# A change to a kernel

A Trainium2 kernel in raw Bass. Each change is traced through the code before it is run; then its result is given, and at the end why.

## The inputs

From the reference program:

~~~python
D_MODEL = 1024
BATCH = 1
SEQ = 512
DEPTH = 1
CHUNK = 64
POOL_WINDOWS = (2, 4, 8, 16)
POOL_GROUPS = len(POOL_WINDOWS)
D_POOL = D_MODEL // 2
POOL_GC = D_POOL // POOL_GROUPS
RWKV_HEAD = 64
D_RWKV = D_MODEL
RWKV_HEADS = D_RWKV // RWKV_HEAD
D_DECAY_LORA = 64
D_AAA_LORA = 64
D_GATE_LORA = 160
D_FF = 4 * D_MODEL
N_BRANCH = 2
D_SHIFTED = 3 * D_RWKV + D_DECAY_LORA + D_AAA_LORA + D_GATE_LORA
D_IN = D_POOL + D_SHIFTED + N_BRANCH * D_MODEL
SHIFT_SPLITS = (D_RWKV, 2 * D_RWKV, 3 * D_RWKV, 3 * D_RWKV + D_DECAY_LORA,
                3 * D_RWKV + D_DECAY_LORA + D_AAA_LORA)
ALPHA = (2 * DEPTH) ** 0.25
BETA = (8 * DEPTH) ** -0.25
LN_EPS = 1e-5
GN_EPS = 64e-5
kernel_name = "hybrid_pool_rwkv7_adaln_deepnorm"
_drawn_inputs = setup_inputs
def setup_inputs(seed: int = 0) -> dict:
    key = jax.random.key(seed)
    ks = jax.random.split(key, 28)
    L = DEPTH
    def nrm(k, shape, scale):
        return jax.random.normal(k, shape, jnp.float32) * scale
    return {
        "x": nrm(ks[0], (BATCH, SEQ, D_MODEL), 1.0),
        "c": nrm(ks[1], (BATCH, D_MODEL), 1.0),
        "w_ada": nrm(ks[2], (L, D_MODEL, 6 * D_MODEL), 0.5 * D_MODEL ** -0.5),
        "b_ada": nrm(ks[3], (L, 6 * D_MODEL), 0.02),
        "w_in": nrm(ks[4], (L, D_MODEL, D_IN), D_MODEL ** -0.5),
        "mu_shift": jax.random.uniform(ks[5], (L, D_SHIFTED), jnp.float32),
        "pool_mix": nrm(ks[6], (L, POOL_GROUPS, POOL_GC, POOL_GC), POOL_GC ** -0.5),
        "pool_scale": 1.0 + nrm(ks[7], (L, D_POOL), 0.1),
        "w_pool_up": nrm(ks[8], (L, D_POOL, D_MODEL), D_POOL ** -0.5),
        "w0": jax.random.uniform(ks[9], (L, D_RWKV), jnp.float32, -4.0, 1.0),
        "w_decay_up": nrm(ks[10], (L, D_DECAY_LORA, D_RWKV), 0.5 * D_DECAY_LORA ** -0.5),
        "a0": nrm(ks[11], (L, D_RWKV), 0.5),
        "w_aaa_up": nrm(ks[12], (L, D_AAA_LORA, D_RWKV), 0.5 * D_AAA_LORA ** -0.5),
        "w_gate_up": nrm(ks[13], (L, D_GATE_LORA, D_RWKV), D_GATE_LORA ** -0.5),
        "k_k": 0.85 + nrm(ks[14], (L, D_RWKV), 0.05),
        "k_a": 1.0 + nrm(ks[15], (L, D_RWKV), 0.05),
        "r_k": nrm(ks[16], (L, RWKV_HEADS, RWKV_HEAD), 0.1),
        "gn_g": 1.0 + nrm(ks[17], (L, D_RWKV), 0.05),
        "gn_b": nrm(ks[18], (L, D_RWKV), 0.02),
        "w_rwkv_up": nrm(ks[19], (L, D_RWKV, D_MODEL), D_RWKV ** -0.5),
        "w_out": nrm(ks[20], (L, D_MODEL, D_MODEL), BETA * D_MODEL ** -0.5),
        "ln1_g": 1.0 + nrm(ks[21], (L, D_MODEL), 0.05),
        "ln1_b": nrm(ks[22], (L, D_MODEL), 0.02),
        "w_ff1": nrm(ks[23], (L, D_MODEL, D_FF), D_MODEL ** -0.5),
        "w_ff2": nrm(ks[24], (L, D_FF, D_MODEL), BETA * D_FF ** -0.5),
        "ln2_g": 1.0 + nrm(ks[25], (L, D_MODEL), 0.05),
        "ln2_b": nrm(ks[26], (L, D_MODEL), 0.02),
    }
def setup_inputs(seed=0):
    import zlib
    import numpy as np
    out = dict(_drawn_inputs(seed))
    spreads = {}
    factors = {'w_decay_up': 5.059,
     'k_k': 8.0,
     'k_a': 5.424,
     'gn_g': 7.825,
     'gn_b': 28.394,
     'ln1_b': 2.713,
     'ln2_b': 2.806,
     'pool_scale': 3.348}
    for name, (base, spread) in spreads.items():
        noise = np.random.default_rng([zlib.crc32(name.encode()), seed]).standard_normal(out[name].shape)
        drawn = base * np.exp(spread * noise) if base else spread * noise
        out[name] = __import__('jax').numpy.asarray(drawn.astype(out[name].dtype))
    for name, factor in factors.items():
        out[name] = (out[name] * factor).astype(out[name].dtype)
    return out
~~~

## The kernel

This version passes the check below. Parts that the changes do not touch are left out, as marked.

~~~python
import itertools
from contextlib import ExitStack
import concourse.bass as bass
from concourse import mybir
P = 128
ALU = mybir.AluOpType
ACT = mybir.ActivationFunctionType
AX_X = mybir.AxisListType.X
F32 = mybir.dt.float32
F32R = mybir.dt.float32r
def build(nc, x, c, w_ada, b_ada, w_in, mu_shift, pool_mix, pool_scale, w_pool_up, w0, w_decay_up, a0,
          w_aaa_up, w_gate_up, k_k, k_a, r_k, gn_g, gn_b, w_rwkv_up, w_out, ln1_g, ln1_b, w_ff1, w_ff2,
          ln2_g, ln2_b, out):
    S, D = x.shape[1], x.shape[2]
    KT = D // P
    TB = S // P
    H = r_k.shape[1]
    N = r_k.shape[2]
    PAIRS = H * N // P
    C = 64
# ... lines 21 to 36 left out
    with ctx:
# ... lines 38 to 43 left out
        def sem(name):
            if name not in sems:
                sems[name] = ctx.enter_context(nc.semaphore(name))
            return sems[name]
        xrows, res = same_place(("xrows", [P, TB, D], F32), ("res", [P, KT, S], F32))
# ... lines 49 to 51 left out
        h2_hi, = same_place(("h2_hi", [P, KT, S], F32R))
        y = sb("y", [P, KT, S])
        RING = 2
        w_raw = [sb(f"w_raw{s}", [P, KT, P]) for s in range(RING)]
        w_hi = [sb(f"w_hi{s}", [P, KT, P], F32R) for s in range(RING)]
        w_lo = [sb(f"w_lo{s}", [P, KT, P], F32R) for s in range(RING)]
# ... lines 58 to 72 left out
        ident = sb("ident", [P, P])
# ... lines 74 to 82 left out
        mod = sb("mod", [P, 48])
# ... lines 84 to 112 left out
        h2_lo, = same_place(("h2_lo", [P, KT, S], F32R))
# ... lines 114 to 128 left out
        mix_hi, mix_lo = sb("mix_hi", [P, KT, S], F32R), sb("mix_lo", [P, KT, S], F32R)
        small = sb("small", [P, 64])
        stat = sb("stat", [P, 2 * TB, 6])
        b_low = [ctx.enter_context(nc.psum_tensor(f"bank{b}", [P, 512], F32)) for b in range(2)]
        pset = [ctx.enter_context(nc.psum_tensor(f"set{s}", [P, 2, 512], F32)) for s in range(3)]
        bank = [b_low[0][:, :], b_low[1][:, :]] + [pset[b // 2][:, b % 2, :] for b in range(6)]
# ... lines 135 to 140 left out
        def h2_f32(f):
            return (t2[:, :], t3[:, :], left[:, 0, :], left[:, 1, :])[f % 4]
# ... lines 143 to 155 left out
        def by_half(t, rows=slice(0, P)):
            return Q[rows, t * BPT:(t + 1) * BPT, :].rearrange("p (h g c) v -> p g h (c v)", h=2, g=2)
        def one_g(t, g, rows=slice(0, P)):
# ... lines 159 to 201 left out
        def wait_set_free(eng, name, it):
# ... lines 203 to 216 left out
            elif prev == "mod":
# ... lines 218 to 249 left out
        K_UP = len(srcs)
# ... lines 251 to 260 left out
            plan((K_RU, K_PU), n, ups(n))
        K_OUT = len(srcs)
        NOUT = KT
        srcs += [None] * NOUT
        K_FF = len(srcs)
        DFF = w_ff1.shape[2]
        NU = DFF // (4 * P)
# ... lines 268 to 274 stand in the diff
        def slot_of(k):
            if k < K_UP:
                return k % 2
            if k < K_FF:
                return (2, 0, 1)[(k - K_UP) % 3]
            return SLOT[k - K_FF]
        ring_raws = itertools.cycle((0, 1, 2))
        def raw_slot_of(k):
            if k < K_UP:
                return k % 2
            if srcs[k] is not None:
                return next(ring_raws) if k < K_FF else CHUNK_RAW[k - K_FF]
            return 3 + (k - K_OUT) % 3 if k < K_FF else FORM_RAW[FORMS[k - K_FORM]]
        raw_of = [raw_slot_of(k) for k in range(len(srcs))]
        before, seen = [], {}
        for k in range(len(srcs)):
            before.append(seen.get(slot_of(k)))
            seen[slot_of(k)] = k
# ... lines 293 to 334 left out
        for g, at in enumerate(((2, 3), (4, 5, 7), (8, 9, 10, 11), (12, 13, 14, 15, 16))):
# ... lines 336 to 338 left out
        def col(idx, rows=P):
            return params[0:rows, idx:idx + 1]
        def der(idx, rows=P):
            return derived[0:rows, idx:idx + 1]
# ... lines 343 to 347 left out
        def part_of(k, buf):
            return cut_to(k, buf[slot_of(k)])
        def two_by(tile):
            return tile[:, :, :].rearrange("p k n -> p (k n)").rearrange("p (i f) -> p i f", i=2)
        def load_chunk(sp, k):
            if raw_before[k] is not None:
                sp.wait_ge(sem("lo_ready"), raw_before[k] + 1)
            if raw_of[k] == 7:
                sp.wait_ge(sem("w_used"), K_PU[KT - 1] + 1)
            sp.dma_start(raw_part(k), srcs[k]).then_inc(sem(f"w_in{raw_of[k]}"), 16)
        LAST_FORM = dict(B11="T2", B12="T3", B21="T4", B22="B22")
        def load_out(sp, o):
            z, at = o // 4, o % 4
            if o >= 3:
                sp.wait_ge(sem("lo_ready"), K_OUT + o - 3 + 1)
            src = w_out[0, 2 * P * at:2 * P * (at + 1), z * S:(z + 1) * S].rearrange("(i p) f -> p i f", p=P)
            sp.dma_start(two_by(w_raw[3 + o % 3]), src).then_inc(sem(f"w_in{3 + o % 3}"), 16)
        def load_quarter(sp, u, name):
# ... lines 366 to 370 left out
            elif name == "B22":
                sp.wait_ge(sem("w_used"), K_PU[KT - 1] + 1)
            else:
                sp.wait_ge(sem("lo_ready"), K_OUT + {"B11": 6, "B12": 7, "B21": 5}[name] + 1)
            src = w_ff2[0, (4 * u + 2 * i) * P:(4 * u + 2 * i + 2) * P, z * S:(z + 1) * S].rearrange("(i p) f -> p i f", p=P)
            sp.dma_start(two_by(w_raw[raw]), src).then_inc(sem(f"w_in{raw}"), 16)
# ... lines 377 to 381 left out
        OUT_BANKS = ((4, 5, 0, 1), (2, 3, 6, 7))
# ... lines 383 to 385 left out
        def lup_next(sp, n):
            for q in range(2):
                if n >= 1:
                    wait_made(sp, f"lora{q}", n - 2)
                cols = slice((2 * n + q) * P, (2 * n + q + 1) * P)
                sp.dma_start(lup[0:DW, q, 0, :], w_decay_up[0, :, cols]).then_inc(sem("lup_in"), 16)
                sp.dma_start(lup[DW:P, q, 0, :], w_aaa_up[0, :, cols]).then_inc(sem("lup_in"), 16)
        def gup_next(sp, n):
            if n >= 1:
                wait_made(sp, "gate", n)
            for q in range(2):
                cols = slice((2 * n + q) * P, (2 * n + q + 1) * P)
# ... lines 398 to 403 stand in the diff
            if m in LO_BY_DVE and (unit or m > 3):
                eng.wait_ge(sem("lo_by_dve"), units * 5 + (5 * unit + m - 3))
            elif unit == 0 and m < 4:
                eng.wait_ge(sem("lo_ready"), K_FF + m + 1)
            elif m < 4:
                eng.wait_ge(sem("lo_ready"), units * 6 + (K_FF + 4 + 6 * (unit - 1) + 4 + m + 1))
            else:
                eng.wait_ge(sem("lo_ready"), units * 6 + (K_FF + 4 + 6 * unit + m - 7 + 1))
        def loop_link(eng, counts, q, per, step):
            base, seen = {name: counts.get(name, 0) for name in per}, {}
            def link(ins, name=None):
                name = name or step
                seen[name] = seen.get(name, 0) + 1
                ins.then_inc(sem(name), 1)
                eng.wait_ge(sem(name), q * per[name] + (base[name] + seen[name]))
# ... lines 419 to 423 left out
        def _(sp):
            def prow(ap):
                return ap.rearrange("o (r f) -> (o r) f", f=P)
            rows = [(0, rows1["b_ada"], prow(b_ada)), (0, rows1["mu"], prow(mu_shift[:, 0:26 * P])), (0, rows1["w0"], prow(w0)),
# ... lines 428 to 432 left out
            for q in range(2 * KT):
# ... lines 434 to 438 left out
                if 2 <= q < 2 + len(rows):
                    tab, at, src = rows[q - 2]
                    sp.dma_start(ptab[at:at + src.shape[0], tab, 0:src.shape[1]], src).then_inc(sem("params_in"), 16)
                sp.dma_start(ada[q % NADA][:, :], w_ada[0, kt * P:(kt + 1) * P, sec * D:(sec + 1) * D]).then_inc(sem(f"ada_in{q % NADA}"), 16)
                if q == KT - 1:
                    for j in range(TB):
                        sp.dma_start(xtok[:, j, :], x[0, j * P:(j + 1) * P, :]).then_inc(sem("x_in"), 16)
            for tab, at, src in rows[2 * KT - 2:]:
# ... lines 447 to 451 left out
            for k in range(RING, K_UP):
# ... lines 453 to 458 left out
            for k in (K_UP, K_UP + 1):
# ... lines 460 to 495 left out
            sp.wait_ge(sem("stored"), 16 * TB)
        @block.gpsimd
        def _(pool):
            counts = {}
            def link(ins, name=None):
                key = name or "pool_step"
                counts[key] = counts.get(key, 0) + 1
                ins.then_inc(sem(key), 1)
                pool.wait_ge(sem(key), counts[key])
# ... lines 505 to 524 left out
            for z in range(2):
                half = slice(z * C, (z + 1) * C)
# ... lines 527 to 541 left out
            def split_lo(k):
                pool.wait_ge(sem("hi_ready"), k + 1)
                link(pool.tensor_tensor(part_of(k, w_lo), raw_part(k), part_of(k, w_hi).bitcast(F32), ALU.subtract), "lo_ready")
            for k in range(2):
                split_lo(k)
            for f in range(1, KT, 2):
                pool.wait_ge(sem("h_f32"), f + 1)
                pool.wait_ge(sem("h_hi_ready"), f + 1)
                link(pool.tensor_tensor(h_lo[:, f, :], hf[f % 4][:, :], h_hi[:, f, :].bitcast(F32), ALU.subtract), "h_lo_by_pool")
            pool.wait_ge(sem("h_lo_by_dve"), KT // 2)
            for k in range(2, 5):
                split_lo(k)
            def over_tokens(dc):
                return dc[:, :, :, :].rearrange("p h g c -> p (h g c)").unsqueeze(2).to_broadcast([P, 16, C])
            def y_low(m):
                pool.wait_ge(sem("y_hi_ready"), m + 1)
                link(pool.tensor_tensor(y_lo[:, m, :], y[:, m, :], y_hi[:, m, :].bitcast(F32), ALU.subtract), "y_lo_ready")
            def slot(it, s):
# ... lines 560 to 573 left out
                if it == QUADS and s in (2, 5):
                    for m in range(s - 2, s + 1):
                        y_low(m)
                if splitting(it, s) is not None:
                    split_lo(splitting(it, s))
            for it in range(-1, QUADS + 1):
                for s in range(SLOTS):
# ... lines 581 to 594 stand in the diff
                pool.wait_ge(sem("hi_ready"), K_FF + m + 1)
                link(pool.tensor_tensor(w_lo[SLOT[m]][:, :, :], w_raw[FORM_RAW[FORMS[m - 4]]][:, :, :], w_hi[SLOT[m]][:, :, :].bitcast(F32),
                                        ALU.subtract), "lo_ready")
            with pool.Fori(0, NU - 1) as q:
                again = loop_link(pool, counts, q, {"lo_ready": 6}, "pool_step")
                for m in (0, 1, 7, 8, 9, 10):
                    pool.wait_ge(sem("hi_ready"), q * PER + (K_FF + PER + m + 1))
                    raw = w_raw[CHUNK_RAW[m] if m < 4 else FORM_RAW[FORMS[m - 4]]]
                    again(pool.tensor_tensor(w_lo[SLOT[m]][:, :, :], raw[:, :, :], w_hi[SLOT[m]][:, :, :].bitcast(F32), ALU.subtract), "lo_ready")
# ... lines 604 to 608 left out
        def _(act):
            counts = {}
            def link(ins, name=None):
                key = name or "act_step"
                counts[key] = counts.get(key, 0) + 1
                ins.then_inc(sem(key), 1)
                act.wait_ge(sem(key), counts[key])
            def split_hi(k):
                if K_OUT <= k < K_FF:
                    act.wait_ge(sem("scaled"), k - K_OUT + 1)
# ... lines 619 to 626 left out
                if before[k] is not None:
                    act.wait_ge(sem("w_used"), before[k] + 1)
                link(act.activation(part_of(k, w_hi), raw_part(k), ACT.Copy), "hi_ready")
                assert counts["hi_ready"] == k + 1
            def shift_first(k, dst, mucol, rows=P):
                act.wait_ge(sem("w_used"), k + 1)
                link(act.activation(dst, in_bank(k)[0:rows, :], ACT.Copy, scale=der(OMM + mucol, rows)), "kept")
            act.dma_start(crow[:, :], c.rearrange("o (r f) -> (o r) f", f=P)).then_inc(sem("c_in"), 16)
            act.wait_ge(sem("c_cols"), 1)
            link(act.activation(derived[:, CS:CS + KT], derived[:, CCOL:CCOL + KT], ACT.Tanh, scale=0.5), "c_tanh")
            for k in range(2):
                split_hi(k)
            for f in range(KT):
                act.wait_ge(sem("h_f32"), f + 1)
                link(act.activation(h_hi[:, f, :], hf[f % 4][:, :], ACT.Copy), "h_hi_ready")
            for k, (dst, mucol, rows) in enumerate(((xwa, 24, P), (xg0, 25, P), (xg1, 26, DG1))):
                shift_first(k, dst[0:rows, :], mucol, rows)
# ... lines 644 to 647 left out
                else:
                    link(act.activation(dst[0:rows, :], dst[0:rows, :], ACT.Tanh, scale=0.5), "lora_act")
            def keep(tile, name, it):
                wait_made(act, name, it)
                link(act.activation(by_half(tile), psum_flat(set_of(name)), ACT.Copy), "act_kept")
# ... lines 653 to 709 left out
            def gate_tanh(n, m):
                k = (K_GP, K_GR)[m][n]
                act.wait_ge(sem("w_used"), k + 1)
# ... lines 713 to 726 left out
            def slot(it, s):
# ... lines 728 to 740 left out
                elif k is not None and k < K_GATE:
                    g = k - NCHUNK
                    act.wait_ge(sem("w_used"), k + 1)
# ... lines 744 to 804 left out
                if tail and s == 13:
# ... lines 806 to 808 left out
                    for q in range(2):
                        m = 2 * (it - 1) + q
                        link(act.activation(y[:, m, :], pset[set_of("yT")][:, q, :], ACT.Identity, scale=col(rows1["gn_g"] + m),
                                            bias=col(P + rows2["gn_b"] + m)), "y_turned")
# ... lines 813 to 840 left out
            def pool_scaled(g):
# ... lines 842 to 844 left out
                link(act.activation(lnv[:, :], bank[4 + g % 2], ACT.Copy, scale=col(P + 8 + g)), "pool_scaled")
                link(act.activation(mp_hi[:, g, :], lnv[:, :], ACT.Copy), "mp_hi_ready")
            def high_raw(link, n):
                i = n % 2
                if n % 4 < 2:
                    link(act.activation(a_hi[:, 0, i, :], left[:, i, 0:S // 2], ACT.Copy), "a_hi")
                else:
                    link(act.activation(a_hi[:, 2:4, i, :], halves(right(n)), ACT.Copy), "a_hi")
            def high_sums(link, n, units=0):
                i = n % 2
                act.wait_ge(sem("a_summed"), units * 4 + (n + 1))
                if n % 4 < 2:
                    link(act.activation(a_hi[:, 1, i, :], a_sum[:, 0, :], ACT.Copy), "a_hi")
                else:
                    link(act.activation(a_hi[:, 4:7, i, :], a_sum[:, 1:4, :], ACT.Copy), "a_hi")
            def mixed_hi(n):
                act.wait_ge(sem("mix_sum"), n + 1)
                link(act.activation(mix_hi[:, n, :], f1[:, :], ACT.Copy), "mixed_hi")
            for m in (PAIRS - 2, PAIRS - 1):
                y_high(m)
            split_hi(K_UP)
# ... lines 866 to 869 left out
            split_hi(K_UP + 1)
            for g in range(2, GP):
                pool_scaled(g)
            split_hi(K_UP + 2)
# ... lines 874 to 876 left out
            for n in range(1, KT):
# ... lines 878 to 882 left out
                if n + 3 == KT - 1:
                    for j in range(TB):
                        act.dma_start(xrows[:, j, :], x[0, j * P:(j + 1) * P, :]).then_inc(sem("x_again"), 16)
                split_hi(K_RU[n] + 3)
                if n == KT - 3:
                    act.wait_ge(sem("x_again"), 16 * TB)
                    for j in range(TB):
                        link(act.activation(xrows[:, j, :], xrows[:, j, :], ACT.Copy, scale=ALPHA), "rows_ready")
                split_hi(K_PU[n] + 3)
                mixed_hi(n)
            link(act.activation(small[:, 57:58], ones_col[:, :], ACT.Copy, scale=LN_EPS))
            link(act.activation(small[:, 56:57], ones_col[:, :], ACT.Sqrt))
            for o in range(3, NOUT):
                split_hi(K_OUT + o)
            for m in range(2):
                split_hi(K_FF + m)
            def root(g, stage):
                act.wait_ge(sem("ln_spread"), 2 * stage + g + 1)
                variances = small[:, 20 + 4 * g:24 + 4 * g].rearrange("p (j two) -> p j two", two=2)[:, :, 1]
                link(act.activation(small[:, 32 + 2 * g:34 + 2 * g], variances, ACT.Sqrt, bias=small[:, 57:58]), "ln_std")
# ... lines 903 to 917 stand in the diff
                act.wait_ge(sem("w_used"), q * PER + (base * PER + K_FF + m + 1))
                link(act.activation(f2[:, :], bank[m][:, :], ACT.Relu), "relu")
                if base:
                    act.wait_ge(sem("a_low"), q * 8 + 8 * base)
                link(act.activation(left[:, m, :] if m < 2 else right(m), f2[:, :], ACT.Square), "hidden_raw")
            for m in range(4):
# ... lines 924 to 927 left out
            for m in range(8, PER):
                split_hi(K_FF + m)
            def split_again(link, m, q, base):
                if m < 4:
                    act.wait_ge(sem(f"w_in{CHUNK_RAW[m]}"), q * 16 + 16 * (uses[K_FF + m] + base))
# ... lines 933 to 938 left out
                act.wait_ge(sem("w_used"), q * PER + (base * PER + K_FF + BEFORE[m] + 1))
                raw = w_raw[CHUNK_RAW[m] if m < 4 else FORM_RAW[FORMS[m - 4]]]
                link(act.activation(w_hi[SLOT[m]][:, :, :], raw[:, :, :], ACT.Copy), "hi_ready")
# ... lines 942 to 956 left out
            def out_tokens(at):
                half, z, first = BACK[at]
                act.wait_ge(sem("turned_back"), at + 1)
                for row in range(2):
                    link(act.activation(xt2[:, 2 * half + row, z * S:(z + 1) * S], bank[first + row], ACT.Copy), "out_tokens")
# ... lines 962 to 965 left out
            link(act.activation(xt2[:, 0, :], xt2[:, 0, :], ACT.Identity, scale=small[:, 36:37], bias=small[:, 40:41]), "first_normed")
            root(1, 1)
        @block.vector
        def _(dve):
            counts = {}
            def link(ins, name=None):
                key = name or "dve_step"
                counts[key] = counts.get(key, 0) + 1
                ins.then_inc(sem(key), 1)
                dve.wait_ge(sem(key), counts[key])
            dve.wait_ge(sem("c_turned"), 1)
            link(dve.tensor_copy(derived[:, CCOL:CCOL + KT], bank[0][:, 2 * P:2 * P + KT]), "c_cols")
# ... lines 978 to 1112 left out
            def slot(it, s):
# ... lines 1114 to 1138 left out
                if s == 2 and tail:
                    cols = slice(8 + 8 * it, 16 + 8 * it)
                    wait_made(dve, "mod", it)
                    link(dve.tensor_tensor(mod[:, cols], pset[set_of("mod")][:, 0, 0:KT], params[:, cols], ALU.add), "mod2")
# ... lines 1143 to 1303 left out
            def low_tile(link, m, unit, units=0):
                dve.wait_ge(sem("hi_ready"), units * PER + (K_FF + PER * unit + m + 1))
# ... lines 1306 to 1327 left out
            def scaled_tile(raw, z, row):
                row = row[:, z * S:(z + 1) * S].unsqueeze(1).to_broadcast([P, 2, S])
                link(dve.tensor_tensor(two_by(w_raw[raw]), two_by(w_raw[raw]), row, ALU.mult), "scaled")
            def part(j, z):
                return xrows[:, j, z * S:(z + 1) * S]
            def wait_half(unit, place, row, units=0):
                if row == 0:
                    dve.wait_ge(sem("half_made"), units * NFORM + (NFORM * unit + place + 1))
                else:
                    dve.wait_ge(sem("w_used"), units * PER + (K_FORM + unit * PER + place + 1))
            def take(link, unit, at, row, units=0, sequence=PLAIN):
                wait_half(unit, sequence.index(at), row, units)
                half, z = READ_INTO[at][0] // 2, READ_INTO[at][1]
                tokens = slice(half * S // 2, (half + 1) * S // 2)
                for b in range(2):
                    f = 4 * z + 2 * row + b
                    product = bank[PRODUCTS[at][1] + row][:, b * S // 2:(b + 1) * S // 2]
                    link(dve.scalar_tensor_tensor(out=res[:, f, tokens], in0=product, scalar=mod[:, 40 + f:41 + f], in1=res[:, f, tokens],
# ... lines 1346 to 1348 left out
            mv = small[:, 20:28].rearrange("p (j two) -> p j two", two=2)
            def spreads(g):
                for j in (2 * g, 2 * g + 1):
                    link(dve.bn_aggr(small[:, 20 + 2 * j:22 + 2 * j], stat[:, 2 * j:2 * j + 2, :]), "ln_spread" if j % 2 else None)
            def columns(g, stage):
                dve.wait_ge(sem("ln_std"), 2 * stage + g + 1)
                link(dve.reciprocal(small[:, 36 + 2 * g:38 + 2 * g], small[:, 32 + 2 * g:34 + 2 * g]))
                link(dve.scalar_tensor_tensor(out=small[:, 40 + 2 * g:42 + 2 * g], in0=mv[:, 2 * g:2 * g + 2, 0], scalar=-1.0,
                                              in1=small[:, 36 + 2 * g:38 + 2 * g], op0=ALU.mult, op1=ALU.mult), "ln_cols")
# ... lines 1358 to 1360 left out
            def take_out(j, z):
                if j < TB - 1:
                    dve.wait_ge(sem("out_made"), (TB - 1) * z + j + 1)
                else:
                    dve.wait_ge(sem("w_used"), K_OUT + 4 * z + 4)
                link(dve.tensor_tensor(part(j, z), bank[OUT_BANKS[z][j]], part(j, z), ALU.add), "out_taken")
                statistics(j, z)
            for n in range(KT):
                gate = G[:, 2 * (n % 4):2 * (n % 4) + 2, :]
                dve.wait_ge(sem("gated"), 2 * n + 2)
                dve.wait_ge(sem("w_used"), K_RU[n] + 1)
                link(dve.scalar_tensor_tensor(out=f2[:, :], in0=gate[:, 1, :], scalar=1.0, in1=bank[2 + n % 2], op0=ALU.add, op1=ALU.mult), "ru_taken")
                dve.wait_ge(sem("w_used"), K_PU[n] + 1)
                link(dve.scalar_tensor_tensor(out=f1[:, :], in0=gate[:, 0, :], scalar=1.0, in1=bank[6 + n % 2], op0=ALU.add, op1=ALU.mult), "pu_taken")
                link(dve.tensor_tensor(f1[:, :], f1[:, :], f2[:, :], ALU.add), "mix_sum")
                dve.wait_ge(sem("mixed_hi"), n + 1)
                link(dve.tensor_tensor(mix_lo[:, n, :], f1[:, :], mix_hi[:, n, :].bitcast(F32), ALU.subtract), "mixed")
                if n == 0:
                    dve.wait_ge(sem("gate_row"), 1)
                if 2 <= n <= 4:
                    scaled_out(n - 2)
            for o in range(3, NOUT):
                scaled_out(o)
            dve.wait_ge(sem("rows_ready"), TB)
            for j in range(TB):
# ... lines 1386 to 1408 stand in the diff
                        take(link, unit, at, row, units)
            for m in range(4):
                dve.wait_ge(sem("hidden_raw"), m + 1)
# ... lines 1412 to 1418 stand in the diff
                if m == 1:
                    summed(link, "T2", 0)
                    low_tile(link, 5, 0)
                if m == 2:
                    low_tile(link, 6, 0)
            takes(link, 0)
# ... lines 1425 to 1449 left out
            def turned_statistics(at):
                half, z, first = BACK[at]
                for row in range(2):
# ... lines 1453 to 1457 left out
                    link(dve.bn_stats(stat[:, 2 * j + z, :], bank[first + row] if half else xt2[:, j, z * S:(z + 1) * S]))
            def gain(j):
                mean = small[:, 20 + 2 * j:21 + 2 * j]
                if j < 2:
                    link(dve.scalar_tensor_tensor(out=xt2[:, j, :], in0=xt2[:, j, :], scalar=mean, in1=ln_rows[:, 0, :],
                                                  op0=ALU.subtract, op1=ALU.mult))
                    return
                for half, z, first in BACK[2:]:
                    columns_of = slice(z * S, (z + 1) * S)
                    link(dve.scalar_tensor_tensor(out=xt2[:, j, columns_of], in0=bank[first + j % 2], scalar=mean, in1=ln_rows[:, 0, columns_of],
                                                  op0=ALU.subtract, op1=ALU.mult))
            def shift(j):
                link(dve.scalar_tensor_tensor(out=xt2[:, j, :], in0=xt2[:, j, :], scalar=small[:, 36 + j:37 + j], in1=ln_rows[:, 1, :],
# ... lines 1471 to 1497 left out
        def _(pe):
            pe.wait_ge(sem("ident_ready"), 1)
            pe.wait_ge(sem("c_in"), 16)
            pe.transpose(bank[0][:, 2 * P:2 * P + KT], crow[:, :], ident[0:KT, 0:KT]).then_inc(sem("c_turned"), 1)
# ... lines 1502 to 1507 left out
            pe.wait_ge(sem("x_in"), 16 * TB)
# ... lines 1509 to 1524 left out
            def terms_of(k, m):
                kt, term = m // 3, m % 3
                w, hx = ((w_hi, h_hi), (w_hi, h_lo), (w_lo, h_hi))[term]
                width = srcs[k].shape[2]
                return in_bank(k)[0:width, :], w[slot_of(k)][:, kt, 0:width], hx[:, kt, :]
            for k in range(5):
                pe.wait_ge(sem("lo_ready"), k + 1)
# ... lines 1532 to 1535 left out
                for m in range(3 * KT):
                    if m % 3 == 0:
                        pe.wait_ge(sem(("h_lo_by_dve", "h_lo_by_pool")[m // 3 % 2]), m // 6 + 1)
                    o, w, hx = terms_of(k, m)
                    mm = pe.matmul(o, w, hx, start=(m == 0), stop=(m == 3 * KT - 1))
                mm.then_inc(sem("w_used"), 1)
            pieces_done = [0]
            def gemm_piece():
                k, part = 5 + pieces_done[0] // 6, pieces_done[0] % 6
                pieces_done[0] += 1
                if part == 0:
                    pe.wait_ge(sem("lo_ready"), k + 1)
# ... lines 1548 to 1553 left out
                for m in range(4 * part, 4 * part + 4):
                    o, w, hx = terms_of(k, m)
                    mm = pe.matmul(o, w, hx, start=(m == 0), stop=(m == 3 * KT - 1))
                if part == 5:
                    mm.then_inc(sem("w_used"), 1)
# ... lines 1559 to 1598 left out
            def both_to_pairs(name, it, left, x, z):
                wait_set_free(pe, name, it)
                ps, h = pset[set_of(name)], int(name[2])
                for c in range(HC):
                    for p in range(2):
                        for q in range(2):
                            rows = slice(N * p, N * p + N)
# ... lines 1606 to 1608 left out
            def both_to_heads(name, it, left, x, z):
                wait_set_free(pe, name, it)
                ps, h = pset[set_of(name)], int(name[2])
                for c in range(HC):
                    for p in range(2):
                        for q in range(2):
                            rows = slice(C * q, C * q + C)
# ... lines 1616 to 1655 left out
            def modulation(it):
                pe.wait_ge(sem("ada2_used"), KT * it)
                wait_set_free(pe, "mod", it)
# ... lines 1659 to 1684 left out
            def slot(it, s):
# ... lines 1686 to 1791 left out
                if s == 19 and work:
                    wait_kept(pe, "TB", it)
# ... lines 1794 to 1815 left out
            def product(k, o, hi, lo, free, ready=None, more=0):
                kts = srcs[k].shape[1]
                pe.wait_ge(sem("lo_ready"), more + (k + 1))
# ... lines 1819 to 1825 left out
                mm.then_inc(sem("w_used"), 1)
# ... lines 1827 to 1834 left out
            def pool_up(n):
                product(K_PU[n], bank[6 + n % 2], mp_hi, mp_lo, taken("pu_taken", n - 1),
                        (lambda kt: pe.wait_ge(sem("mp_ready"), kt + 1)) if n == 0 else None)
            def mix_pool(g):
# ... lines 1839 to 1841 left out
                pe.matmul(bank[4 + g % 2], wmix[:, g, :], UP[g][:, :], start=True, stop=True).then_inc(sem("pool_mixed"), 1)
# ... lines 1843 to 1847 left out
            def turn_back(at):
                half, z, first = BACK[at]
                for row in range(2):
                    j = 2 * half + row
                    for f in range(4):
                        mm = pe.transpose(bank[first + row][:, f * P:(f + 1) * P], res[:, 4 * z + f, j * P:(j + 1) * P], ident[:, :])
# ... lines 1854 to 1856 left out
            def quarters(unit, free, units=0, last=False):
                sequence = LAST if last else PLAIN
                for place, at in enumerate(sequence):
                    form, first = PRODUCTS[at]
                    wait_low(pe, 4 + at, unit, units)
                    w = [two_by(half[SLOT[4 + at]]) for half in (w_hi, w_lo)]
                    for row in range(2):
# ... lines 1864 to 1867 left out
                        for b in range(2):
                            to = bank[first + row][:, b * S // 2:(b + 1) * S // 2]
                            columns = slice((2 * row + b) * P, (2 * row + b + 1) * P)
                            for i in range(2):
                                if row == 0 and b == 0:
                                    pe.wait_ge(sem("a_low"), units * 8 + (8 * unit + A_READY[form][i]))
                                for m, (a, wx) in enumerate(((a_hi, w[0]), (a_lo, w[0]), (a_hi, w[1]))):
                                    mm = pe.matmul(to, wx[:, i, columns], a[:, form, i, :],
                                                   start=OPENS[at] and b == 0 and i == 0 and m == 0, stop=i == 1 and m == 2, skip_group_check=True)
# ... lines 1877 to 1885 left out
                    mm.then_inc(sem("w_used"), 1)
                    if last and place == 3:
                        taken_through(unit, 1, units)
                        turn_back(0)
                if last:
                    taken_through(unit, 6, units)
                    turn_back(3)
            for n in range(KT):
                if 1 <= n <= KT - 4:
                    out_gates(n + 3, 0)
# ... lines 1896 to 1902 stand in the diff
                    pe.wait_ge(sem(("pool_scaled", "ru_taken")[z]), (GP, KT)[z])
                    pe.wait_ge(sem(("gated", "pu_taken")[z]), (2 * KT, KT)[z])
# ... lines 1905 to 1952 stand in the diff
                for kt in range(KT):
                    for at, (w, hx) in enumerate(((w_hi, h2_hi), (w_hi, h2_lo), (w_lo, h2_hi))):
                        mm = pe.matmul(bank[m][:, :], w[slot][:, kt, :], hx[:, kt, :], start=(kt == 0 and at == 0),
# ... lines 1956 to 1961 stand in the diff
                    if unit and at in (0, 3):
                        pe.wait_ge(sem("taken"), units * (2 * NFORM) + (2 * NFORM * (unit - 1) + 2 * (6, 0, 0, 5)[at] + row + 1))
# ... lines 1964 to 1971 stand in the diff
                    if m < 2:
                        pe.wait_ge(sem("taken"), q * (2 * NFORM) + (2 + m + 1))
                    else:
                        pe.wait_ge(sem("relu"), q * 4 + (m + 1))
                    hidden_chunk(m, q, 1)
                quarters(1, ff_free(1, q, 1), q, last)
            with pe.Fori(0, NU - 2) as q:
# ... lines 1979 to 1984 left out
def kernel(**inputs):
# ... lines 1986 to 1995 left out
    for i, (shape, dtype) in enumerate(_OUTS):
# ... lines 1997 to 2002 left out
~~~

## The check

Each version is built for the chip and then run in the instruction-level simulator with its race detector on. The run must end, and the outputs must be finite and agree with the reference within bounds. A version can fail by a data race, a semaphore race, a deadlock, NaN or inf, wrong values, a read of memory that it has not written, or a refusal by the build. The simulator fills memory that was never written with NaN and refuses most reads of bytes that still belong to an earlier tile.

## Change 1, to the kernel above

~~~diff
--- before.py
+++ after.py
@@ -268,7 +268,7 @@
         PER = 4 + NFORM
         K_FORM = K_FF + 4
         srcs += [w_cols(w_ff1, m * P) for m in range(4)] + [None] * NFORM
-        SLOT = (2, 0, 1, 3, 2, 0, 1, 3, 2, 0, 1)
+        SLOT = (1, 3, 2, 0, 1, 3, 2, 0, 1, 3, 2)
         BEFORE = (8 - PER, 9 - PER, 10 - PER, 7 - PER, 0, 1, 2, 3, 4, 5, 6)
         CHUNK_RAW = (0, 1, 2, 7)
         OUT_USES = {3: 3, 4: 3, 5: 2, 6: 0}
@@ -398,6 +398,12 @@
                 sp.dma_start(lup[:, q, 1, :], w_gate_up[0, 0:P, cols]).then_inc(sem("gup_in"), 16)
                 sp.dma_start(lup[0:DG1, q, 2, :], w_gate_up[0, P:DG, cols]).then_inc(sem("gup_in"), 16)
         LO_BY_DVE = (2, 3, 4, 5, 6)
+        H = S // 2
+        TURN = ((4, 4, 5, 5, 2, 2, 3, 3), (6, 6, 7, 7, 4, 4, 5, 5))
+        def turned(g, f):
+            return bank[TURN[g][f]][:, f % 2 * H:(f % 2 + 1) * H]
+        def side(g):
+            return slice(g * H, (g + 1) * H)
         BACK = ((0, 0, 2), (0, 1, 0), (1, 1, 2), (1, 0, 6))
         PLAIN, LAST = (0, 1, 2, 3, 4, 5, 6), (0, 1, 2, 3, 5, 4, 6)
         def wait_low(eng, m, unit, units=0):
@@ -581,14 +587,13 @@
                     slot(it, s)
             for m in (PAIRS - 2, PAIRS - 1):
                 y_low(m)
-            for k in range(K_UP, K_FF + 1):
+            for k in range(K_UP, K_FF + 2):
                 split_lo(k)
-            pool.wait_ge(sem("last_x_hat"), 1)
-            split_lo(K_FF + 1)
-            for f in range(1, KT, 2):
-                pool.wait_ge(sem("h2_f32"), f + 1)
-                pool.wait_ge(sem("h2_hi"), f + 1)
-                link(pool.tensor_tensor(h2_lo[:, f, :], h2_f32(f), h2_hi[:, f, :].bitcast(F32), ALU.subtract), "h2_lo_by_pool")
+            for g in range(2):
+                for f in range(1, KT, 2):
+                    pool.wait_ge(sem("h2_f32"), g * KT + f + 1)
+                    pool.wait_ge(sem("h2_hi"), g * KT + f + 1)
+                    link(pool.tensor_tensor(h2_lo[:, f, side(g)], h2_f32(f)[:, side(g)], h2_hi[:, f, side(g)].bitcast(F32), ALU.subtract), "h2_lo_by_pool")
             for k in (K_FF + 2, K_FF + 3):
                 split_lo(k)
             for m in range(7, PER):
@@ -903,15 +908,32 @@
             def normalise(j):
                 act.wait_ge(sem("ln_cols"), j // 2 + 1)
                 link(act.activation(xrows[:, j, :], xrows[:, j, :], ACT.Identity, scale=small[:, 36 + j:37 + j], bias=small[:, 40 + j:41 + j]), "x_hat")
+            def row_high(g, f):
+                act.wait_ge(sem("h2_f32"), g * KT + f + 1)
+                link(act.activation(h2_hi[:, f, side(g)], h2_f32(f)[:, side(g)], ACT.Copy), "h2_hi")
+            def residual(g, f):
+                act.wait_ge(sem("h2_f32"), g * KT + f // 2 * 2 + 2)
+                link(act.activation(res[:, f, side(g)], turned(g, f), ACT.Identity, scale=small[:, f:f + 1], bias=small[:, 8 + f:9 + f]), "res_ready")
             root(0, 0)
             normalise(0)
-            normalise(1)
+            for f in range(2):
+                row_high(0, f)
             root(1, 0)
+            for f in range(2, 4):
+                row_high(0, f)
             normalise(2)
+            for f in range(4, KT):
+                row_high(0, f)
+            for f in range(4):
+                residual(0, f)
+            for f in range(4):
+                row_high(1, f)
+            for f in range(4, KT):
+                residual(0, f)
+            for f in range(4, KT):
+                row_high(1, f)
             for f in range(KT):
-                act.wait_ge(sem("h2_f32"), f + 1)
-                link(act.activation(h2_hi[:, f, :], h2_f32(f), ACT.Copy), "h2_hi")
-                link(act.activation(res[:, f, :], bank[4 + f % 4], ACT.Identity, scale=small[:, f:f + 1], bias=small[:, 8 + f:9 + f]), "res_ready")
+                residual(1, f)
             for m in range(2, 4):
                 split_hi(K_FF + m)
             def relu_of(link, m, q, base):
@@ -1386,23 +1408,37 @@
                 take_out(j, 0)
             for name in ("T1", "T3"):
                 summed(link, name, 0)
+            def x_hat(j):
+                link(dve.tensor_scalar(xrows[:, j, :], xrows[:, j, :], small[:, 20 + 2 * j:21 + 2 * j], small[:, 36 + j:37 + j],
+                                       ALU.subtract, ALU.mult), "x_hat_by_dve")
+            def modulated(g, f):
+                dve.wait_ge(sem("x_turned2"), g * KT + f + 1)
+                if f >= 4:
+                    dve.wait_ge(sem("h2_lo_by_pool"), g * (KT // 2) + f // 2 - 1)
+                link(dve.tensor_scalar(h2_f32(f)[:, side(g)], turned(g, f), mod[:, 32 + f:33 + f], mod[:, 24 + f:25 + f], ALU.mult, ALU.add), "h2_f32")
+            def row_low(g, f):
+                dve.wait_ge(sem("h2_hi"), g * KT + f + 1)
+                link(dve.tensor_tensor(h2_lo[:, f, side(g)], h2_f32(f)[:, side(g)], h2_hi[:, f, side(g)].bitcast(F32), ALU.subtract), "h2_lo_by_dve")
             take_out(0, 1)
             take_out(1, 1)
             spreads(0)
             take_out(2, 1)
             columns(0, 0)
+            x_hat(1)
+            modulated(0, 0)
+            modulated(0, 1)
             take_out(3, 1)
+            row_low(0, 0)
             spreads(1)
+            modulated(0, 2)
+            modulated(0, 3)
             columns(1, 0)
-            link(dve.tensor_scalar(xrows[:, 3, :], xrows[:, 3, :], small[:, 26:27], small[:, 39:40], ALU.subtract, ALU.mult), "last_x_hat")
-            for f in range(KT):
-                dve.wait_ge(sem("x_turned2"), f + 1)
-                if f >= 4:
-                    dve.wait_ge(sem("h2_lo_by_pool"), f // 2 - 1)
-                link(dve.tensor_scalar(h2_f32(f), bank[(4, 5, 6, 7)[f % 4]], mod[:, 32 + f:33 + f], mod[:, 24 + f:25 + f], ALU.mult, ALU.add), "h2_f32")
-                if f % 2 == 1:
-                    dve.wait_ge(sem("h2_hi"), f)
-                    link(dve.tensor_tensor(h2_lo[:, f - 1, :], h2_f32(f - 1), h2_hi[:, f - 1, :].bitcast(F32), ALU.subtract), "h2_lo_by_dve")
+            x_hat(3)
+            row_low(0, 2)
+            for g, f in ((0, 4), (0, 6), (1, 0), (1, 2), (1, 4), (1, 6)):
+                modulated(g, f)
+                modulated(g, f + 1)
+                row_low(g, f)
             def takes(link, unit, units=0):
                 for at in range(1, NFORM):
                     for row in range(2):
@@ -1412,7 +1448,7 @@
                 if m < 3:
                     lows(link, m)
                 else:
-                    dve.wait_ge(sem("res_ready"), KT)
+                    dve.wait_ge(sem("res_ready"), 2 * KT)
                     last_lows(link, m, 0)
                 if m == 0:
                     low_tile(link, 4, 0)
@@ -1896,7 +1932,18 @@
                     out_gates(n + 3, 1)
                 rwkv_up(n)
                 pool_up(n)
-            for o in range(NOUT):
+            def out_rows(o, rows):
+                z, at = o // 4, o % 4
+                wh, wl = two_by(w_hi[slot_of(K_OUT + o)]), two_by(w_lo[slot_of(K_OUT + o)])
+                for j in rows:
+                    for i in range(2):
+                        for m, (a, w) in enumerate(((mix_hi, wh), (mix_lo, wh), (mix_hi, wl))):
+                            mm = pe.matmul(bank[OUT_BANKS[z][j]], a[:, 2 * at + i, j * P:(j + 1) * P], w[:, i, :],
+                                           start=at == 0 and i == 0 and m == 0, stop=at == 3 and i == 1 and m == 2)
+                    if at == 3 and j < TB - 1:
+                        mm.then_inc(sem("out_made"), 1)
+                return mm
+            for o in range(NOUT - 2):
                 z, at = o // 4, o % 4
                 k = K_OUT + o
                 if at == 0:
@@ -1905,48 +1952,47 @@
                 pe.wait_ge(sem("lo_ready"), k + 1)
                 if z == 0:
                     pe.wait_ge(sem("mixed"), 2 * at + 2)
-                wh, wl = two_by(w_hi[slot_of(k)]), two_by(w_lo[slot_of(k)])
-                for j in range(TB):
-                    for i in range(2):
-                        for m, (a, w) in enumerate(((mix_hi, wh), (mix_lo, wh), (mix_hi, wl))):
-                            mm = pe.matmul(bank[OUT_BANKS[z][j]], a[:, 2 * at + i, j * P:(j + 1) * P], w[:, i, :],
-                                           start=at == 0 and i == 0 and m == 0, stop=at == 3 and i == 1 and m == 2)
-                    if at == 3 and j < TB - 1:
-                        mm.then_inc(sem("out_made"), 1)
-                mm.then_inc(sem("w_used"), 1)
-            def turn(f, j):
-                return pe.transpose(bank[(4, 5, 6, 7)[f % 4]][:, j * P:(j + 1) * P], xrows[:, j, f * P:(f + 1) * P], ident[:, :])
+                out_rows(o, range(TB)).then_inc(sem("w_used"), 1)
+            for g in range(2):
+                for o in (NOUT - 2, NOUT - 1):
+                    if g == 0:
+                        pe.wait_ge(sem("lo_ready"), K_OUT + o + 1)
+                    mm = out_rows(o, (2 * g, 2 * g + 1))
+                    if g == 1:
+                        mm.then_inc(sem("w_used"), 1)
+            def turn(g, f):
+                for j in (2 * g, 2 * g + 1):
+                    mm = pe.transpose(turned(g, f)[:, (j - 2 * g) * P:(j - 2 * g + 1) * P], xrows[:, j, f * P:(f + 1) * P], ident[:, :])
+                mm.then_inc(sem("x_turned2"), 1)
             pe.wait_ge(sem("out_taken"), TB)
-            pe.wait_ge(sem("x_hat"), 2)
-            for f in range(2):
-                turn(f, 0)
-                turn(f, 1)
-            pe.wait_ge(sem("x_hat"), 3)
-            turn(0, 2)
-            turn(1, 2)
-            pe.wait_ge(sem("last_x_hat"), 1)
-            turn(0, 3).then_inc(sem("x_turned2"), 1)
-            turn(1, 3).then_inc(sem("x_turned2"), 1)
-            for f in range(2, 4):
-                for j in range(TB):
-                    mm = turn(f, j)
-                mm.then_inc(sem("x_turned2"), 1)
-            for kt in range(KT):
-                pe.wait_ge(sem(("h2_lo_by_dve", "h2_lo_by_pool")[kt % 2]), kt // 2 + 1)
-                if kt < 4:
-                    pe.wait_ge(sem("res_ready"), kt + 1)
-                    for j in range(TB):
-                        mm = turn(kt + 4, j)
-                    mm.then_inc(sem("x_turned2"), 1)
-                for n in range(2):
-                    k = K_FF + n
-                    if kt == 0:
-                        pe.wait_ge(sem("lo_ready"), k + 1)
-                    for m, (w, hx) in enumerate(((w_hi, h2_hi), (w_hi, h2_lo), (w_lo, h2_hi))):
-                        mm = pe.matmul(bank[n][:, :], w[slot_of(k)][:, kt, :], hx[:, kt, :], start=(kt == 0 and m == 0),
-                                       stop=(kt == KT - 1 and m == 2))
-                    if kt == KT - 1:
-                        mm.then_inc(sem("w_used"), 1)
+            pe.wait_ge(sem("x_hat_by_dve"), 1)
+            pe.wait_ge(sem("x_hat"), 1)
+            for f in range(KT):
+                if f == 4:
+                    pe.wait_ge(sem("out_taken"), TB + 2)
+                turn(0, f)
+            for g in range(2):
+                for kt in range(KT):
+                    pe.wait_ge(sem(("h2_lo_by_dve", "h2_lo_by_pool")[kt % 2]), g * (KT // 2) + kt // 2 + 1)
+                    for n in range(2):
+                        k = K_FF + n
+                        if g == 0 and kt == 0:
+                            pe.wait_ge(sem("lo_ready"), k + 1)
+                        for m, (w, hx) in enumerate(((w_hi, h2_hi), (w_hi, h2_lo), (w_lo, h2_hi))):
+                            mm = pe.matmul(bank[n][:, side(g)], w[slot_of(k)][:, kt, :], hx[:, kt, side(g)],
+                                           start=g == 0 and kt == 0 and m == 0, stop=kt == KT - 1 and m == 2, skip_group_check=True)
+                        if g == 1 and kt == KT - 1:
+                            mm.then_inc(sem("w_used"), 1)
+                    if g == 0 and kt == 5:
+                        pe.wait_ge(sem("out_taken"), 2 * TB)
+                        pe.wait_ge(sem("x_hat_by_dve"), 2)
+                        pe.wait_ge(sem("x_hat"), 2)
+                        for f in range(4):
+                            turn(1, f)
+                    if g == 0 and kt == KT - 1:
+                        for f in range(4, KT):
+                            pe.wait_ge(sem("res_ready"), (2, 4)[f // 6])
+                            turn(1, f)
             def hidden_chunk(m, units, base):
                 slot = SLOT[m]
                 wait_low(pe, m, base, units)
@@ -1956,6 +2002,7 @@
                                        stop=(kt == KT - 1 and at == 2))
                 mm.then_inc(sem("w_used"), 1)
             for m in (2, 3):
+                pe.wait_ge(sem("res_ready"), (6, 8)[m - 2])
                 hidden_chunk(m, 0, 0)
             def ff_free(unit, units, base):
                 def free(at, row):
@@ -1964,8 +2011,8 @@
                     elif at == 1:
                         pe.wait_ge(sem("relu"), units * 4 + (4 * base + row + 1))
                 return free
-            pe.wait_ge(sem("h2_f32"), KT)
-            pe.wait_ge(sem("res_ready"), KT)
+            pe.wait_ge(sem("h2_f32"), 2 * KT)
+            pe.wait_ge(sem("res_ready"), 2 * KT)
             quarters(0, ff_free(0, 0, 0))
             def next_unit(q, last=False):
                 for m in range(4):
~~~

### Trace

1. Hunks in order.
- `SLOT` becomes (1,3,2,0,1,3,2,0,1,3,2): the `w_hi`/`w_lo` slots of the FF chunks.
- New `H = S // 2`, `TURN`, `turned`, `side`: half-bank views of banks 2 to 7.
- Pool: splits through `K_FF + 1` without `last_x_hat`; `h2_lo` by halves.
- ACT: `row_high`, `residual`, reordered; semaphores `h2_hi`, `res_ready`.
- DVE: `x_hat`, `modulated`, `row_low` by halves; `res_ready` becomes 2*KT.
- PE: `out_rows`, OUT6/OUT7 done in row pairs; `turn(g, f)`; chunks 0 and 1 by token halves.
- PE: chunks 2 and 3 wait `res_ready` 6 and 8; `quarters` waits doubled counts.

2. Slots. `BEFORE` needs SLOT[4..10] to equal SLOT[0..6]: 1,3,2,0,1,3,2 matches. It also needs SLOT[0..3] to equal SLOT[8],[9],[10],[7]: 1,3,2,0 matches. There are 16 up-chunks, 8 gate chunks and 8 out-chunks from `K_UP` on, so OUT5, OUT6 and OUT7 use slots 1, 2 and 0. Hence `before[K_FF]` is OUT5, `before[K_FF+2]` is OUT6 and `before[K_FF+3]` is OUT7. `split_hi(K_FF)` now waits `w_used` for OUT5. Does that block? OUT5 needs `lo_ready` K_OUT+6 and free banks, neither of which comes from later ACT work. Slot 3 is first used at K_FF+1; its placement is left out, so nothing is concluded from it.

3. `H` formerly was `r_k.shape[1]`. The printed use, `PAIRS = H * N // P`, runs earlier. Other uses would be in left-out lines.

4. Out chunks. The loop covers o=0..5. Then g=0 runs OUT6 and OUT7 on rows 0,1, and g=1 runs rows 2,3 with `w_used`. `out_made` rises at j=0,1 (g=0) and j=2 (g=1), reaching 6; `take_out(2,1)` waits 3+2+1=6. Row 3 waits `w_used` K_OUT+8. No matmul gets two increments, since row 3 has no `out_made`. Counts close.

5. Transpose inputs. `turn(0, f)` reads xrows rows 0 (`x_hat` 1) and 1 (`x_hat_by_dve` 1). `turn(1, f)` reads rows 2 and 3 (both counts 2). Does `res`, named in the same `same_place` call, share bytes with `xrows`? If both began at one offset, the old `turn(5, j)`, issued after `res_ready` 2, would have read row 0 columns 640:768 after `res[:, 1, :]` overwrote them. The old version passes, so the two lie side by side.

6. Banks against earlier contents. `turn(0, 0..3)` uses banks 4 and 5 after `out_taken` TB. f=4 uses bank 2 after TB+2, when banks 2 and 3 are taken. `turn(1, 0..3)` uses banks 6 and 7 after 2*TB. `turn(1,4)` re-uses bank 4 after `res_ready` 2, `turn(1,6)` bank 5 after 4. Chunks 2 and 3 enter banks 2 and 3 after 6 and 8. Old contents are protected.

7. Same bank, two engines, new contents. Bank 4 now holds f=0 in columns 0:256 and f=1 in 256:512. PE runs `turn(0,0)`, whose second transpose does `mm.then_inc(sem("x_turned2"), 1)`, then immediately `turn(0,1)`; only f==4 has a wait. DVE has passed `x_hat(1)` and stands at `dve.wait_ge(sem("x_turned2"), g * KT + f + 1)` = 1, then reads `turned(0, 0)`, bank 4 columns 0:256. Is anything ordering that read against the transposes of `turn(0,1)` into bank 4 columns 256:512? PE waits for no DVE increment between them, and DVE does not wait for count 2 before `modulated(0,0)`. Nothing orders them.

8. Do disjoint columns matter? The Trainium skill's PSUM page says that two engines on one bank and one 32-partition quadrant at once collide, a TensorE write with a VectorE read included, even at disjoint columns. Both accesses cover all 128 partitions. PE waited for `x_hat_by_dve` 1, so DVE reaches its wait close to when PE starts; the increment of `turn(0,0)` frees the DVE while PE proceeds to `turn(0,1)`.

9. The pattern repeats: (0,2)/(0,3) in bank 5, (1,0)/(1,1) in bank 6, (1,4)/(1,5) in bank 4. By contrast `residual` waits `h2_f32` at `g * KT + f // 2 * 2 + 2`, both halves of a bank, so ACT reads after DVE has finished with it. For residual(0,0) that is 2. ACT against DVE therefore closes; PE against DVE has no such pair wait. The old version turned one f per whole bank and counted `x_turned2` after all four j.

10. Buffer re-use in `h2_f32(f)`. modulated(0,4) waits `h2_lo_by_pool` 1, modulated(0,7) waits 2, modulated(1,4) waits 5, modulated(1,7) waits 6. Pool's f=1 of g=1 is its fifth increment, so each odd buffer is free. Even buffers were read by DVE's own linked `row_low`, which waited on `h2_hi`. modulated(1,0) writes the other column side. Closes.

11. Deadlock check. DVE: modulated(0,0),(0,1), take_out(3,1), row_low(0,0) with `h2_hi` 1, spreads(1). ACT: row_high(0,0),(0,1), then root(1,0) with `ln_spread` 2. DVE then needs `ln_std` 2, given by root(1,0). normalise(2) needs `ln_cols` 2, given by columns(1,0). PE at kt=5 needs `h2_lo_by_pool` 3 and then `x_hat` 2, both produced without turn(1,*). At kt=7 it needs `res_ready` 2 and 4, which ACT issues before `row_high(1,0)`. No cycle.

12. Accumulation. For bank n only g=0, kt=0, m=0 has start. The skill page says this clears the whole bank's bits, so g=1's first write on columns 256:512 overwrites, then accumulates. `w_used` rises for n=0 and n=1 at g=1, kt=7. Values close.

13. Ranking. Slots, counts, deadlock, buffers and accumulation close as far as printed lines show. The open fault is step 7: `turn(0,1)` writes bank 4 while `modulated(0,0)` reads it with no ordering. It is met in the first pair of turns and is likely on any schedule. The forecast is a race by PSUM bank conflict; the remaining chance is that the check judges PSUM overlap by bytes only.

Verdict before the run: it fails with a data race (chance of passing: 38 in 100).

### Result

The version failed with a data race.

~~~text
PsumBankConflict: PSUM bank conflict (core 0): DVE READ(set1) and the earlier PE WRITE(set1) both use PSUM bank 4, partitions 0-31, and nothing orders them: the earlier instruction is PE instruction #5507 and engine DVE is only synchronized with PE instructions through #5505.
Prior Instruction I-10802 :  PE Matmult out=[dt.float32@set1_set+384:[[1024, 128], [1, 128]]] in=[dt.float32@ident_set:[[128, 128], [1, 128]], dt.float32@xrows_set+1152:[[4096, 128], [1, 128]]] start_tensor_calc=True stop_tensor_calc=True is_transpose=True tile_size=(128, 128) tile_position=(0, 0)  update:S[x_turned2]++1
Current Instruction I-3910 : DVE TensorScalarPtr wait:S[x_turned2]>=1 out=[dt.float32@t2_set:[[512, 128], [1, 256]]] in=[dt.float32@set1_set:[[1024, 128], [1, 256]], dt.float32@mod_set+32:[[48, 128], [1, 1]], dt.float32@mod_set+24:[[48, 128], [1, 1]]] op0=AluOpType.mult reverse0=False op1=AluOpType.add reverse1=False apply_transpose=False is_tensor_scalar_addr=False is_scalar_tensor_tensor=False is_tensor_tensor_scan=False negate_second_output=False  update:S[h2_f32]++1
~~~

## Trying a fix

Step 7 found this fault. The DVE read of `set1`, bank 4, is `modulated(0, 0)` with `S[x_turned2]>=1`; PE #5507 is the second transpose of `turn(0, 1)`, at column 384, while count 1 covers only #5505. The repair must make DVE wait for both turns of a bank, at every pair.

~~~diff
--- before.py
+++ after.py
@@ -1413,5 +1413,5 @@
                                        ALU.subtract, ALU.mult), "x_hat_by_dve")
             def modulated(g, f):
-                dve.wait_ge(sem("x_turned2"), g * KT + f + 1)
+                dve.wait_ge(sem("x_turned2"), g * KT + f // 2 * 2 + 2)
                 if f >= 4:
                     dve.wait_ge(sem("h2_lo_by_pool"), g * (KT // 2) + f // 2 - 1)
~~~

The even tile of each pair now waits for its neighbour's turn, so no PE write to that bank remains open. No cycle appears: both turns of a pair stand behind the same PE waits, and none needs that pair's `h2_f32`. Re-use of banks 4 and 5 stays behind `res_ready` 2 and 4. What may still be hidden is slot 3's earlier first use, or a left-out use of the rebound `H`; both rest on lines not printed. Chance of passing: 84 in 100.

The patched version passed the check.

The patch cures the fault in the simulator; it was not run on a chip. Each even f gives up the overlap of its DVE read with its neighbour's turn; the row halves stay. "The repair must make DVE wait" is too narrow: PE could instead wait for the even tile's `h2_f32` before the odd turn. The forecast's doubts about slot 3 and the rebound `H` rested on left-out lines; the pass shows no damage from either.

## Why change 1 failed

The deciding rule is on the Trainium skill's PSUM page: engines must be kept apart by bank and 32-partition quadrant, not by address, so disjoint columns do not help.

In the kernel before the change each f had a whole bank, and `x_turned2` rose after all four of its transposes. A chip would be harmed whenever the accesses overlap: that page reports `PSUM_COLLISION`, and mostly wrong data for colliding readers.

The trace in hindsight. The forecast of a race by PSUM bank conflict was right. Step 7 decided it, step 8 supplied the bank and quadrant rule, and step 9 the repeats in banks 5, 6 and 4.

The counts recompute: `out_made` reaches 6, `modulated(1,4)` waits for 5 and `modulated(1,7)` for 6. Step 3 rested on left-out lines, step 2 left slot 3's placement open, and step 5 inferred the layout of `xrows` and `res`. The patched version keeps all three unchanged and passes, so in the simulator they do no damage. Its pass also bears out steps 11 and 12 on deadlock and accumulation there. The doubt in step 13, whether overlap is judged by bytes only, is settled by the message: it names the bank and partitions.

To carry over. When a change packs two producers' tiles into one PSUM bank, check that a read by another engine is ordered against every write into the same bank and 32-partition quadrant, not only against the writes of the columns it reads. Either the reader waits for the neighbour's write, or that write waits for the read.
